# A change to a kernel

A Trainium2 kernel in raw Bass. Each change is traced through the code before it is run; then its result is given, and at the end why.

## The inputs

From the reference program:

~~~python
D_MODEL = 1024
BATCH = 1
SEQ = 256
DEPTH = 2
N_MIXERS = 2
Q_BLOCK = 128
ROPE_THETA = 10000.0
NORM_EPS = 1e-6
DIFF_HEAD_DIM = 64
DIFF_HEADS = D_MODEL // (2 * DIFF_HEAD_DIM)
DIFF_QK_WIDTH = DIFF_HEADS * 2 * DIFF_HEAD_DIM
DIFF_V_DIM = 2 * DIFF_HEAD_DIM
DIFF_V_WIDTH = DIFF_HEADS * DIFF_V_DIM
MLA_NOPE = 128
MLA_ROPE = 64
MLA_QK_DIM = MLA_NOPE + MLA_ROPE
MLA_V = 128
MLA_HEADS = D_MODEL // MLA_V
MLA_Q_LORA = 3 * D_MODEL // 8
MLA_KV_LORA = D_MODEL // 4
MLA_A_WIDTH = MLA_Q_LORA + MLA_KV_LORA + MLA_ROPE
N_GROUPS = 8
EXPERTS_PER_GROUP = 8
N_EXPERTS = N_GROUPS * EXPERTS_PER_GROUP
TOP_K = 2
EXPERT_FF = D_MODEL // 4
DEPTH_2 = 1
HEAD_DIM = 64
N_HEADS_SWA = D_MODEL // (2 * HEAD_DIM)
N_KV_SWA = max(1, N_HEADS_SWA // 4)
N_HEADS_FOX = D_MODEL // (2 * HEAD_DIM)
WINDOW = 128
BLOCK = 128
D_FF = ((8 * D_MODEL // 3 + 127) // 128) * 128
CONV_WIDTH = 3
EPS = 1e-6
NEG = -1e30
Q_A = N_HEADS_SWA * HEAD_DIM
KV_A = N_KV_SWA * HEAD_DIM
F_B = N_HEADS_FOX
def setup_inputs(seed=0):
    out = dict(first_inputs(seed))
    for name, value in second_inputs(seed + 1).items():
        if name != "x":
            out[name + "_2"] = value
    return out
def setup_inputs(seed=0):
    import zlib
    import numpy as np
    out = dict(_drawn_inputs(seed))
    spreads = {}
    factors = {'diff_lambda_k2': 4.106,
     'mla_q_a_norm': 5.603,
     'mla_kv_a_norm': 2.992,
     'mla_q_norm': 7.694,
     'mla_k_norm': 5.313,
     'moe_b_group': 3.882,
     'moe_b_expert': 3.93,
     'b_ada_2': 3.371,
     'g_attn_2': 7.717,
     'b_f_2': 3.42,
     'sinks_2': 170.309,
     'g_mlp_2': 4.803,
     'conv_b_2': 8.0}
    for name, (base, spread) in spreads.items():
        noise = np.random.default_rng([zlib.crc32(name.encode()), seed]).standard_normal(out[name].shape)
        drawn = base * np.exp(spread * noise) if base else spread * noise
        out[name] = __import__('jax').numpy.asarray(drawn.astype(out[name].dtype))
    for name, factor in factors.items():
        out[name] = (out[name] * factor).astype(out[name].dtype)
    return out
~~~

## The kernel

This version passes the check below. Parts that the changes do not touch are left out, as marked.

~~~python
import math
from contextlib import ExitStack
import numpy as np
import concourse.bass as bass
from concourse import mybir
ALU = mybir.AluOpType
ACT = mybir.ActivationFunctionType
F32 = mybir.dt.float32
I32 = mybir.dt.int32
AX = mybir.AxisListType.X
P = 128
S = 256
TT = S // P
D = 1024
# ... lines 15 to 33 left out
MLA_Q, MLA_KV, MLA_QK, NOPE = 384, 256, 192, 128
# ... lines 35 to 38 left out
SPAN = 3 * P
# ... lines 40 to 70 left out
    before = (np.arange(P)[:, None] < np.arange(P)[None, :]).astype(np.float32)
# ... lines 72 to 76 left out
def build(nc, t, out):
    with ExitStack() as ctx:
# ... lines 79 to 88 left out
        def shared(kind, total):
            if kind not in counted_up:
                counted_up[kind] = [ctx.enter_context(nc.semaphore(kind)), 0]
            signal = Signal(*counted_up[kind])
            counted_up[kind][1] += total
            return signal
        X = sb("X", [P, TT, D])
        hn = sb("hn", [P, TT, D])
# ... lines 97 to 102 left out
        stat = sb("stat", [P, 512])
# ... lines 104 to 108 left out
        ident, ones, before = at["ident"], at["ones"], at["before"]
# ... lines 110 to 138 left out
        bank = [ctx.enter_context(nc.psum_tensor(f"bank{i}", [P, NB], F32)) for i in range(8)]
# ... lines 140 to 180 left out
        def norm_stage(tile_ready, gain, shift=None, extra=(), late_root=False):
            st = Stage()
            squares, rooted = shared("norm_squares", TT), shared("norm_rooted", TT)
            scaled = shared("norm_scaled", 0 if late_root else TT)
            turned, out_v, out_a = shared("norm_turned", TT), shared("norm_out_v", TT), shared("norm_out_a", TT)
            ssq, rstd = stat[:, 0:TT], stat[:, 2:2 + TT]
            def square(act, tt):
                tile_ready(act, tt)
                nc.scalar.activation(hn[:, tt, :], X[:, tt, :], ACT.Square,
# ... lines 190 to 196 left out
            def scale(dve, tt):
                tile_ready(dve, tt)
                dve.wait_ge(*rooted(tt + 1))
                nc.vector.tensor_scalar(hn[:, tt, :], X[:, tt, :], rstd[:, tt:tt + 1], None,
                                        ALU.mult).then_inc(scaled.sem, 1)
            def turn(pe, tt):
# ... lines 203 to 206 left out
                rows = X if late_root else hn
# ... lines 208 to 211 left out
            def evac(eng, tt, scalar):
# ... lines 213 to 215 left out
                for k in range(4):
                    c = k + 4 * scalar
                    dst, ps = hT[:, c, tt * P:(tt + 1) * P], bank[4 + 2 * tt + scalar][:, k * P:(k + 1) * P]
                    if scalar:
                        i = nc.scalar.activation(dst, ps, ACT.Identity, scale=gain[:, c:c + 1],
                                                 bias=shift[:, c:c + 1] if shift is not None else 0.0)
                    elif shift is None:
                        i = nc.vector.tensor_scalar(dst, ps, gain[:, c:c + 1], None, ALU.mult)
                    else:
                        i = nc.vector.tensor_scalar(dst, ps, gain[:, c:c + 1], shift[:, c:c + 1], ALU.mult, ALU.add)
# ... lines 226 to 231 left out
            st.square, st.root, st.scale, st.turn, st.evac, st.tile = square, root, scale, turn, evac, tile
# ... lines 233 to 245 left out
        def close_vector(dve, products, norm):
            products.add(dve, 0, 0)
            products.add(dve, 0, 1)
            norm.scale(dve, 0)
# ... lines 250 to 252 left out
            norm.scale(dve, 1)
# ... lines 254 to 270 left out
        def out_stage(blocks, lhs, add_to):
            st = Stage()
            summed, added = shared("block_summed", 2), shared("block_added", 2 * TT)
# ... lines 274 to 296 left out
        def project_stage(name, ready, lhs, blocks, evac, fold=None, sbanks=(0, 1, 2, 3)):
            st = Stage()
            copied = shared("product_copied", TT * len(blocks))
            def ps(n, tt):
# ... lines 301 to 303 left out
            def tensor(pe):
                for n, (w, parts) in enumerate(blocks):
                    if n >= 2:
                        pe.wait_ge(*copied(2 * (n - 1)))
                    total = sum(p[2] for p in parts)
                    for tiles in ([(0,), (1,)] if n == 0 else [(0, 1)]):
# ... lines 310 to 312 left out
                        for u, view, cn, keep in parts:
                            unit_here(pe, u)
                            for tt in tiles:
                                for c in range(cn):
                                    i = nc.tensor.matmul(ps(n, tt)[:, 0:w], lhs(seen + c, tt), view(slot(u))[:, c, :],
# ... lines 318 to 324 left out
            for n, (w, parts) in enumerate(blocks):
# ... lines 326 to 333 left out
            def drain(eng):
                for n, (w, parts) in enumerate(blocks):
                    block_ready(eng, n)
                    for tt in range(TT):
                        evac(eng, n, tt, ps(n, tt)[:, 0:w]).then_inc(copied.sem, 1)
                    if fold:
                        fold(eng, n)
            st.tensor, st.drain, st.copied = tensor, drain, copied
# ... lines 342 to 356 left out
        def turn_stage(name, ready, jobs, scalar_only=False, fill_ready=None, bank0=4):
            st = Stage()
            fills = [jobs[i:i + 2] for i in range(0, len(jobs), 2)]
            by_scalar = [scalar_only or f % 2 == 1 for f in range(len(fills))]
            turned, out_v, out_a = (shared("turn_done", len(fills)), shared("turn_out_v", by_scalar.count(False)),
                                    shared("turn_out_a", by_scalar.count(True)))
            def left(eng, f):
                (eng.wait_ge(*(out_a if by_scalar[f] else out_v)(by_scalar[0:f + 1].count(by_scalar[f]))))
            def tensor(pe):
                ready(pe)
                for f, fill in enumerate(fills):
                    if f >= 2:
                        left(pe, f - 2)
                    if fill_ready:
                        fill_ready(pe, f)
                    for k, (src, w, dst, scale) in enumerate(fill):
                        for tt in range(TT):
                            i = nc.tensor.transpose(bank[bank0 + f % 2][0:w, k * S + tt * P:k * S + (tt + 1) * P],
                                                    src(tt), ident)
                    i.then_inc(turned.sem, 1)
            def evac(eng, scalar):
                for f, fill in enumerate(fills):
                    if by_scalar[f] != scalar:
                        continue
                    eng.wait_ge(*turned(f + 1))
                    for k, (src, w, dst, scale) in enumerate(fill):
                        ps = bank[bank0 + f % 2][0:w, k * S:(k + 1) * S]
                        if scalar and scale is not None:
                            i = nc.scalar.activation(dst, ps, ACT.Identity, scale=scale)
                        elif scalar:
                            i = nc.scalar.activation(dst, ps, ACT.Copy)
                        elif scale is not None:
                            i = nc.vector.tensor_scalar(dst, ps, scale, None, ALU.mult)
                        else:
                            i = nc.vector.tensor_copy(dst, ps)
                    i.then_inc((out_a if scalar else out_v).sem, 1)
            def vector(dve):
                evac(dve, False)
            def scalar(act):
                evac(act, True)
            def done(eng):
                eng.wait_ge(*out_v(by_scalar.count(False)))
                eng.wait_ge(*out_a(by_scalar.count(True)))
            st.tensor, st.vector, st.scalar, st.ready = tensor, vector, scalar, done
            return st
        SC = BC[:, 8192:8192 + 4 * SPAN].rearrange("p (b m s) -> p b m s", b=2, m=2)
        def attention_stage(name, ready, heads, scale, dv_w, bias, filler=None, mix=None, sink=False, squares=None):
# ... lines 404 to 406 left out
            scored, masked, maxed = (shared("head_scored", maps * n), shared("head_masked", maps * n),
                                     shared("head_maxed", n))
            exped, mixed, turned = (shared("head_exped", n), shared("head_mixed", n if mix else 0),
                                    shared("head_turned", n))
            copied, summed, stored = shared("head_copied", n), shared("head_summed", n), shared("head_stored", n)
            nmax = stat[:, 16:24].rearrange("p (b m t) -> p b m t", b=2, m=2)
            den = stat[:, 24:32].rearrange("p (b m t) -> p b m t", b=2, m=2)
            rden = stat[:, 32:40].rearrange("p (b m t) -> p b m t", b=2, m=2)
            dsink = stat[:, 40:44].rearrange("p (b t) -> p b t", b=2)
# ... lines 416 to 420 left out
            def tensor(pe):
                ready(pe)
                def score(h):
                    if h >= 2:
                        pe.wait_ge(*masked(maps * (h - 1)))
                    for m in range(maps):
                        ps = bank[(h % 2) * 2 + m]
                        pairs = heads[h][0][m]
                        for tt, (a, b) in enumerate(ranges):
                            for j, (q, k) in enumerate(pairs):
                                i = nc.tensor.matmul(ps[:, a:b], q(tt), k(0, b - a), start=(j == 0),
                                                     stop=(j == len(pairs) - 1))
                        i.then_inc(scored.sem, 1)
                def turn(h):
                    pe.wait_ge(*(mixed if mix else exped)(h + 1))
                    if h >= 2:
                        pe.wait_ge(*copied(h - 1))
# ... lines 438 to 441 left out
                def sum_v(h):
                    pe.wait_ge(*copied(h + 1))
                    if h >= obanks:
                        pe.wait_ge(*stored(h - obanks + 1))
                    ps = obank(h)
                    v = heads[h][1]
                    p = pT[:, h % 2, :]
                    nc.tensor.matmul(ps[:, 0, :], p[:, 0:P], v(0), start=True, stop=True)
                    nc.tensor.matmul(ps[:, 1, :], p[:, P:2 * P], v(0), start=True, stop=False)
                    nc.tensor.matmul(ps[:, 1, :], p[:, 2 * P:SPAN], v(1), start=False,
# ... lines 452 to 463 left out
            def vector(dve):
                def mask(h):
                    if h >= 2:
                        dve.wait_ge(*turned(h - 1))
                    for m in range(maps):
                        ps = bank[(h % 2) * 2 + m][:, 0:SPAN]
                        b = bias(h, dve)
                        dve.wait_ge(*scored(maps * h + m + 1))
                        nc.vector.scalar_tensor_tensor(out=SC[:, h % 2, m, :], in0=ps, scalar=scale, in1=b,
                                                       op0=ALU.mult, op1=ALU.add).then_inc(masked.sem, 1)
                    dve.wait_ge(*masked(maps * (h + 1)))
                    for m in range(maps):
                        for tt, (a, b) in enumerate(ranges):
# ... lines 477 to 483 left out
                def weigh(h):
# ... lines 485 to 491 left out
                    if mix:
# ... lines 493 to 495 left out
                        for tt, (a, b) in enumerate(ranges):
# ... lines 497 to 500 left out
                def store(h):
                    dve.wait_ge(*summed(h + 1))
                    ps = obank(h)
                    col = dv_w * heads[h][3]
                    for tt in range(TT):
                        i = nc.vector.tensor_scalar(heads[h][2](tt), ps[:, tt, col:col + dv_w],
# ... lines 507 to 516 left out
            def scalar(act):
                def exps(h):
                    act.wait_ge(*maxed(h + 1))
                    for m in range(maps):
                        for tt, (a, b) in enumerate(ranges):
# ... lines 522 to 529 left out
                def copy(h):
# ... lines 531 to 533 left out
                    nc.scalar.activation(pT[:, h % 2, :], bank[4 + h % 2][:, 0:SPAN], ACT.Copy).then_inc(copied.sem, 1)
# ... lines 535 to 552 left out
        def start_sync(sp):
# ... lines 554 to 568 left out
            for k, name in enumerate(("q1", "k1", "q2", "k2")):
# ... lines 570 to 577 left out
            ld(mla_gain[:, 5:6], t["mla_q_norm"][0:1, 0:NOPE].rearrange("a p -> p a"))
            ld(mla_gain[:, 6:7], t["mla_k_norm"][0:1, 0:NOPE].rearrange("a p -> p a"))
# ... lines 580 to 616 left out
        nsink = stat[:, 48:56]
        def fold_rope(which):
            for qk in range(2):
                g = BC[:, 384 + 64 * qk:448 + 64 * qk] if which == 0 else qk_gain[:, qk, NOPE:MLA_QK]
# ... lines 621 to 626 left out
        def setup_scalar(act):
# ... lines 628 to 630 left out
            nc.scalar.activation(csig, ccol, ACT.Exp, scale=-1.0).then_inc(lam_exp.sem, 1)
        def copy_qkv(eng, n, tt, ps):
            n1.have_root(eng)
            return nc.scalar.activation(qkv[:, tt, n * NB:(n + 1) * NB], ps, ACT.Copy, scale=n1.rstd[:, tt:tt + 1])
        p1_sq, p1_ss, p1_rs = shared("head_sq", 8), shared("head_ss", 8), shared("head_rs", 8)
        sq1 = hn[:, 0, :].rearrange("p (b n) -> p b n", b=2)
        rot1 = hn[:, 1, :].rearrange("p (b n) -> p b n", b=2)
        def square_qk(act, n):
            if n >= 4:
                return
            for tt in range(TT):
                j = 2 * n + tt
                act.wait_ge(*p1.copied(j + 1))
# ... lines 644 to 657 left out
        def rope_vector(dve):
            for n in range(4):
                for tt in range(TT):
# ... lines 661 to 663 left out
                    nc.vector.tensor_reduce(stat[:, 64 + 8 * (j % 2):72 + 8 * (j % 2)],
# ... lines 665 to 670 left out
                    r = stat[:, 80 + 8 * (j % 2):88 + 8 * (j % 2)].unsqueeze(2).broadcast_to([P, 8, ROT])
                    dv.done(nc.vector.tensor_tensor(x, t1, r, ALU.mult))
            nc.vector.tensor_copy(stat[:, 8:9], stat[:, 64:65]).then_inc(p1_qk.sem, 1)
        def rope_gpsimd(pool):
            for j in range(8):
                pool.wait_ge(*p1_ss(j + 1))
                a, b = 64 + 8 * (j % 2), 80 + 8 * (j % 2)
                po.done(nc.gpsimd.tensor_scalar(stat[:, 96:104], stat[:, a:a + 8], 1.0 / ROT, EPS, ALU.mult, ALU.add))
                nc.gpsimd.tensor_tensor(stat[:, b:b + 8], stat[:, 96:104], half[:, 0:8], ALU.pow).then_inc(p1_rs.sem, 1)
# ... lines 680 to 686 left out
        t1 = turn_stage("t1", t1_ready, jobs)
        class Conditioning:
            def __init__(self, g0, g1, heads, at_bank):
# ... lines 690 to 693 left out
                self.copied = shared("mod_copied", total)
                self.stored = shared("mod_stored", 16 * total)
# ... lines 696 to 700 left out
            def tensor(self, pe, h):
                for g, c, u in self.jobs[h]:
                    if c == 0 and g > self.g0:
                        pe.wait_ge(*self.copied(g - self.g0))
# ... lines 705 to 709 left out
            def scalar(self, act, h):
                for g, c, u in self.jobs[h]:
# ... lines 712 to 717 left out
                    nc.scalar.activation(modrow[:, :], self.bank[:, :], ACT.Copy).then_inc(self.copied.sem, 1)
                    act.wait_ge(*self.copied(j + 1))
                    act.dma_start(mod_dram[g * UNIT:(g + 1) * UNIT].rearrange("(q n) -> q n", q=4),
                                  modrow[0:P:32, :]).then_inc(self.stored.sem, 16)
            def bank_read(self, eng):
                eng.wait_ge(*self.copied(self.total))
# ... lines 724 to 726 left out
        def diff_head(h):
# ... lines 728 to 730 left out
            return ([part(0), part(1)], lambda kt: qkv[:, kt, 2 * D + h * P:2 * D + (h + 1) * P],
                    lambda tt: hn[:, tt, h * P:(h + 1) * P], 0)
        n_sq, n_rs, n_out = shared("sum_sq", 8), shared("sum_rs", 8), shared("sum_out", 4)
        sub_sq = BC[:, 9728:9728 + TT * P].rearrange("p (t d) -> p t d", t=TT)
        def a1_ready(pe):
            t1.ready(pe)
            pe.wait_ge(*set_up(1))
            pe.wait_ge(*p1.copied(12))
        def sub_squares(act, h):
            if h:
                act.wait_ge(*n_sq(h))
            for tt in range(TT):
                i = nc.scalar.activation(sub_sq[:, tt, :], hn[:, tt, h * P:(h + 1) * P], ACT.Square,
                                         accum_out=stat[:, 64 + 8 * tt + h:65 + 8 * tt + h])
# ... lines 745 to 747 left out
        def sub_vector(dve):
            o = hn[:, :, :].rearrange("p t (h d) -> p t h d", d=P)
            r = stat[:, 80:96].rearrange("p (t h) -> p t h", t=TT)
# ... lines 751 to 755 left out
        def sub_gpsimd(pool):
            for h in range(HEADS):
                pool.wait_ge(*n_sq(h + 1))
                ss = stat[:, 64 + h:80:8]
                po.done(nc.gpsimd.tensor_scalar(ss, ss, 1.0 / P, EPS, ALU.mult, ALU.add))
                nc.gpsimd.tensor_tensor(stat[:, 80 + h:96:8], ss, half[:, 0:TT], ALU.pow).then_inc(n_rs.sem, 1)
        def heads_turned(name, ready, scale=None, fill_ready=None):
            return turn_stage(name, ready, [(lambda tt, c=c: hn[:, tt, c * P:(c + 1) * P], P, hT[:, c, :], scale)
                                            for c in range(DC)], fill_ready=fill_ready)
        t2 = heads_turned("t2", a1.ready, subln, lambda pe, f: pe.wait_ge(*n_out(f + 1)))
        def add_x(tt, n, ps):
            xs = X[:, tt, n * NB:(n + 1) * NB]
            return nc.vector.tensor_tensor(xs, xs, ps, ALU.add)
# ... lines 769 to 771 left out
        def moe(layer, name, x_ready, x_free, filler, after_norm=None):
# ... lines 773 to 776 left out
            table_in, logits, gexp, gexp_in = (shared("table_in", 48), shared("logits", 1), shared("gexp", 2),
                                               shared("gexp_in", 1))
            picked, counted, ranked = shared("picked", 1), shared("counted", 1), shared("ranked", 1)
            rank_spread, ordered = shared("rank_spread", 1), shared("ordered", 1)
            diagonal, replicated, overflow = shared("diagonal", 1), shared("replicated", 1), shared("overflow", 1)
            one_hot, gathered = shared("one_hot", BLOCKS), shared("gathered", BLOCKS)
            tokens_v, tokens_a = shared("tokens_v", BLOCKS), shared("tokens_a", BLOCKS)
            exped, hid_ready, h_turned = (shared("gate_exped", BLOCKS), shared("hid_ready", BLOCKS),
                                          shared("hid_turned", BLOCKS))
            hT_ready, share_ready = shared("hidT_ready", BLOCKS), shared("share_ready", BLOCKS)
            hn_ready = shared("hn_ready", TT)
            rows_v, rows_a, last_share = shared("rows_v", BLOCKS), shared("rows_a", BLOCKS), shared("last_share", 1)
            VSTEPS = 7
            vstep = shared("block_step", VSTEPS * BLOCKS - 2)
            summed, added = shared("moe_summed", 4), shared("moe_added", 4)
# ... lines 792 to 819 left out
            tokens_by_channel = hn[:, :, :].rearrange("p t (c j) -> p t c j", c=DC)
# ... lines 821 to 835 left out
            restart = stat[:, 432:448]
# ... lines 837 to 855 left out
            def tensor(pe):
# ... lines 857 to 890 left out
                def gate_up(cap, weights):
                    for part in range(2):
                        ws = [u.rearrange("p (c f) -> p c f", c=DC) for u in weights[part]]
                        for c in range(DC):
                            for q, u in enumerate(ws):
# ... lines 896 to 903 left out
                def down(cap, weights):
                    ws = [u.rearrange("p (c n) -> p c n", c=2) for u in weights]
                    for nb in range(2):
                        for c in range(2):
                            for q, u in enumerate(ws):
# ... lines 909 to 1197 left out
            def scalar(act):
                for tt in range(TT):
                    act.wait_ge(*nrm.rooted(tt + 1))
                    nc.scalar.activation(tokens_by_channel[:, tt, :, :], X[:, tt, :].rearrange("p (j c) -> p c j", c=DC),
                                         ACT.Copy, scale=nrm.rstd[:, tt:tt + 1]).then_inc(hn_ready.sem, 1)
# ... lines 1203 to 1205 left out
                nc.scalar.activation(stat[:, 9:10], half[:, 0:1], ACT.Copy).then_inc(f_down.sem, 1)
                def tokens(b):
                    act.wait_ge(*gathered(b + 1))
                    for c in range(4, DC):
                        i = nc.scalar.activation(xg[:, c, :], TOKENS[1][:, (c - 4) * P:(c - 3) * P], ACT.Identity,
                                                 scale=gain[:, c:c + 1])
                    i.then_inc(tokens_a.sem, 1)
                def copy_hidden(rows):
                    return nc.scalar.activation(hidT[:, :, 0:rows],
                                                HID[:, 0:2 * P].rearrange("p (c n) -> p c n", c=2)[:, :, 0:rows], ACT.Copy)
                def block(b, m, kind, following, i=None):
                    act.wait_ge(*after_gates(m, kind))
                    nc.scalar.activation(eb[:, 0, :], GATE[:, 0:FF], ACT.Exp, scale=-1.0).then_inc(exped.sem, 1)
                    if i is None and b == 0:
                        filler.scalar(act, 7)
                    act.wait_ge(*h_turned(b + 1))
                    copy_hidden(P).then_inc(hT_ready.sem, 1)
                    if following is not None:
                        tokens(b + 1)
                    act.wait_ge(*after_down(m, kind))
                    nc.scalar.activation(yrow[:, NB:D], SIDE[1][:, :], ACT.Copy).then_inc(rows_a.sem, 1)
                tokens(0)
                first_blocks(block)
                with act.Fori(0, QUADS - 1) as i:
                    block(i + 3, i * 12 + 24, QUAD, QUAD, i)
                block(BLOCKS - 1, 3 * E - 12, QUAD, None)
                act.wait_ge(*overflow(1))
                over = act.value_load(over_i[0:1, 0:1], min_val=0, max_val=S)
                with act.If(over > 0):
                    with act.Fori(0, E * WINDOWS) as n:
                        act.wait_ge(*f_up(n + 1))
                        nc.scalar.activation(eb[0:CAP, 0, :], GATE[0:CAP, 0:FF], ACT.Exp, scale=-1.0).then_inc(f_exp.sem, 1)
                        act.wait_ge(*f_turned(n + 1))
                        copy_hidden(CAP).then_inc(f_hT.sem, 1)
            def sync(sp):
                def load(m, w, expert, i=None):
                    u = base + m
                    s, earlier = units[u][2], units[u][4]
                    if m < RING or i is not None or m >= RING + EXTRA:
                        sp.wait_ge(*unit_done(earlier + 1 if i is None else i * (12 * PER) + (earlier + 1)))
                    expert_src = w[bass.ds(expert, 1), :, :].rearrange("e (p c) n -> p (e c n)", p=P)
                    sp.dma_start(slot(u), expert_src).then_inc(unit_full[s].sem, 16)
                def load_block(m, kind, numbers, parts=(0, 1, 2), i=None):
                    n = kind.experts
                    for part in parts:
                        for q in range(n):
                            load(m + part * n + q, (gate_w, up_w, down_w)[part], numbers[q], i)
                def ordered_block(m, kind, place, i=None):
                    load_block(m, kind, [sp.value_load(order_i[0:1, bass.ds(place + q, 1)] if i is not None else
                                                       order_i[0:1, place + q:place + q + 1], min_val=0, max_val=E - 1)
                                         for q in range(kind.experts)], i=i)
                x_free(sp)
                load_block(12, PAIR, (4, 5), parts=(0, 1))
                load_block(0, QUAD, (0, 1, 2, 3))
                load_block(12, PAIR, (4, 5), parts=(2,))
                sp.wait_ge(*ordered(1))
                ordered_block(18, PAIR, 0)
                with sp.Fori(0, LOOPED) as i:
                    for j in range(PER):
                        ordered_block(24 + 12 * j, QUAD, i * 16 + (2 + 4 * j), i)
                for j in range(2):
                    ordered_block(3 * E - 24 + 12 * j, QUAD, SORTED - 8 + 4 * j)
            def gpsimd(pool):
                x_free(pool)
                pool.dma_start(router_w[:, :, 0:GROUPS],
                               t["moe_w_group"][layer].rearrange("(p c) n -> p c n", c=DC)).then_inc(table_in.sem, 16)
                pool.dma_start(router_w[:, :, GROUPS:],
                               t["moe_w_expert"][layer].rearrange("(p c) n -> p c n", c=DC)).then_inc(table_in.sem, 16)
                pool.dma_start(tables, later["experts"]).then_inc(table_in.sem, 16)
                nrm.root(pool)
                if after_norm:
                    after_norm(pool)
                pool.wait_ge(*overflow(1))
                pool.wait_ge(*rows_v(BLOCKS))
                over = pool.value_load(over_i[0:1, 0:1], min_val=0, max_val=S)
                with pool.If(over > 0):
                    with pool.Fori(0, E) as e:
                        pool.wait_ge(*f_down(e * WINDOWS + 1))
                        for k, w in enumerate((gate_w, up_w, down_w)):
                            pool.dma_start(f_weights[:, k * 2048:(k + 1) * 2048],
                                           w[bass.ds(e, 1), :, :].rearrange("e (p c) n -> p (e c n)", p=P)
                                           ).then_inc(f_full.sem, 16)
            def tile_done(eng, tt):
                eng.wait_ge(*added(2 * (tt + 1)))
            st.tensor, st.vector, st.scalar, st.gpsimd, st.sync = tensor, vector, scalar, gpsimd, sync
            st.product, st.add, st.ready = product, add, tile_done
            return st
        cond2 = Conditioning(1, 2, 8, 1)
        m1_base = len(units)
        m1 = moe(0, "m1", o1.ready, a1.ready, cond2)
        m1_units = (m1_base, m1_base + 3 * E)
        n2 = norm_stage(m1.ready, gains[:, 0, 1, :], late_root=True)
        A_WIDTH = MLA_Q + MLA_KV + ROT
        def copy_a(eng, n, tt, ps):
# ... lines 1300 to 1306 stand in the diff
            act.wait_ge(*pa.copied(2 * k + 2))
            for tt in range(TT):
                nc.scalar.activation(BC[:, k * 1024 + tt * 512:k * 1024 + tt * 512 + b - a], hn[:, tt, a:b], ACT.Square,
                                     accum_out=stat[:, 64 + 2 * k + tt:65 + 2 * k + tt]).then_inc(a_sq.sem, 1)
        pa = project_stage("pa", turned_tile(n2), hT_lhs, square_units(t["mla_w_a"][0], A_WIDTH), copy_a, latent_scalar)
        def latent_gpsimd(pool):
# ... lines 1313 to 1343 stand in the diff
        kv_src = t["mla_w_kvb"][0].rearrange("(p c) n -> p c n", c=2)
        kv_blocks = []
        for n in range(2):
            u = plan(lambda a: a.rearrange("p (c n) -> p c n", c=2), kv_src[:, :, n * 1024:(n + 1) * 1024])
            for hf in range(2):
                kv_blocks.append((NB, [(u, lambda a, hf=hf: a.rearrange("p (c n) -> p c n", c=2)[:, :, hf * NB:(hf + 1) * NB],
                                        2, hf == 0)]))
        def q_left(pe, tt):
            pe.wait_ge(*pq.copied(8))
        l_sq, l_ss, l_rs = shared("head_sq", 16), shared("head_ss", 16), shared("head_rs", 16)
        l_pe, l_qk = sem("l_pe"), sem("l_qk")
        l_items = [(x[:, tt, 2 * n:2 * n + 2, :], qk, tt) for qk, x in enumerate((q_l, k_l))
                   for n in range(4) for tt in range(TT)]
        L_HEADS = 2
        l_spare = (hn[:, :, :].rearrange("p t d -> p (t d)"), hT[:, :, :].rearrange("p c s -> p (c s)"))
        def l_squares(j):
            return l_spare[j % 2][:, 0:L_HEADS * MLA_QK].rearrange("p (h d) -> p h d", h=L_HEADS)
        def heads_scalar(act, items):
            for j in items:
                x, qk, tt = l_items[j]
                act.wait_ge(*l_pe(2))
                act.wait_ge(*(pkv if qk else pq).copied(j % 8 // 2 * 2 + 2))
                if j >= 2:
                    act.wait_ge(*l_ss(j - 1))
                nc.scalar.activation(l_squares(j), x, ACT.Square).then_inc(l_sq.sem, 1)
        pkv = project_stage("pkv", q_left, lambda c, tt: cT[:, 3 + c, tt * P:(tt + 1) * P], kv_blocks, copy_kv,
                            lambda act, n: heads_scalar(act, (8 + 2 * n, 9 + 2 * n)))
        def heads_gpsimd(pool):
            for j in range(len(l_items)):
                pool.wait_ge(*l_ss(j + 1))
                a, b, n = 64 + 8 * (j % 2), 80 + 8 * (j % 2), L_HEADS
                mean = stat[:, a + 32:a + 32 + n]
                po.done(nc.gpsimd.tensor_scalar(mean, stat[:, a:a + n], 1.0 / MLA_QK, EPS, ALU.mult, ALU.add))
                nc.gpsimd.tensor_tensor(stat[:, b:b + n], mean, half[:, 0:n], ALU.pow).then_inc(l_rs.sem, 1)
        def heads_vector(dve):
            for tt in range(TT):
                nc.vector.tensor_copy(k_l[:, tt, :, NOPE:], hn[:, tt, MLA_Q + MLA_KV:A_WIDTH].unsqueeze(1)
                                      .broadcast_to([P, HEADS, ROT])).then_inc(l_pe.sem, 1)
            dve.wait_ge(*l_pe(2))
            n = L_HEADS
            t1_, t2_ = (a[:, 1536:1536 + n * ROT].rearrange("p (h d) -> p h d", h=n) for a in l_spare)
            def sums(j):
                dve.wait_ge(*l_sq(j + 1))
                if j >= 2:
                    dve.wait_ge(*l_rs(j - 1))
                nc.vector.tensor_reduce(stat[:, 64 + 8 * (j % 2):64 + 8 * (j % 2) + n], l_squares(j), AX,
                                        ALU.add).then_inc(l_ss.sem, 1)
            for j, (x, qk, tt) in enumerate(l_items):
                if tt == 0:
                    sums(j)
                    sums(j + 1)
                rotate(dve, x[:, :, NOPE:], None, ROT, n, qk, tt, t1_, t2_)
                dve.wait_ge(*l_rs(j + 1))
                r = stat[:, 80 + 8 * (j % 2):80 + 8 * (j % 2) + n].unsqueeze(2)
                nc.vector.tensor_tensor(x[:, :, 0:NOPE], x[:, :, 0:NOPE], r.broadcast_to([P, n, NOPE]), ALU.mult)
                nc.vector.tensor_tensor(x[:, :, NOPE:], t1_, r.broadcast_to([P, n, ROT]),
                                        ALU.mult).then_inc(l_qk.sem, 1)
                dve.wait_ge(*l_qk(j + 1))
        nopeT = BC[:, 0:16 * S].rearrange("p (h k s) -> p h k s", h=HEADS, k=2)
        peT = BC[:, 16 * S:32 * S].rearrange("p (h k s) -> p h k s", h=HEADS, k=2)
        def l_turn(name, x, k, **how):
            jobs = []
            for h in range(HEADS):
                jobs.append((lambda tt, h=h: x[:, tt, h, 0:NOPE], P, nopeT[:, h, k, :], mla_gain[:, 5 + k:6 + k]))
                jobs.append((lambda tt, h=h: x[:, tt, h, NOPE:], ROT, peT[0:ROT, h, k, :], None))
            return turn_stage(name, lambda pe: pe.wait_ge(*l_qk(8 * k + 8)), jobs, **how)
        t4q = l_turn("t4q", q_l, 0, scalar_only=True)
        t4k = l_turn("t4k", k_l, 1, bank0=6)
        def rotary_zero_gpsimd(pool):
            m1.ready(pool, 1)
            pool.wait_ge(*n2.rooted(TT))
            nc.gpsimd.memset(BC[ROT:P, 16 * S:32 * S], 0.0).then_inc(pe_zeroed.sem, 1)
        def l_turned(pe):
            pe.wait_ge(*pe_zeroed(1))
            t4q.ready(pe)
            t4k.ready(pe)
        def latent_head(h):
            pairs = [(lambda tt, x=x: x[:, h, 0, tt * P:(tt + 1) * P], lambda k0, k1, x=x: x[:, h, 1, k0:k1])
                     for x in (nopeT, peT)]
            return ([pairs], lambda kt: v_l[:, kt, h, :], lambda tt: hn[:, tt, h * P:(h + 1) * P], 0)
# ... lines 1424 to 1432 left out
        b_cols = stat[:, 256:288].rearrange("p (k c) -> p k c", k=4)
        MOD = (0, 1, 3, 4)
        def conditioning_gpsimd(pool):
            cond3.ready(pool)
            for k, m in enumerate(MOD):
# ... lines 1438 to 1462 left out
        def copy_z(eng, n, tt, ps):
            return nc.scalar.activation(z[:, tt, z_at[n]:z_at[n] + ps.shape[1]], ps, ACT.Copy)
# ... lines 1465 to 1477 left out
        def channels_tensor(pe):
            for f, u in enumerate(turned_units):
                if f < 4:
                    pe.wait_ge(*pz.copied(4 if f < 2 else 6))
# ... lines 1482 to 1492 left out
        def channels_evac(eng, f):
            eng.wait_ge(*unit_done(turned_units[f] + 1))
            ps = bank[(2 + f) % 4]
            copy = (lambda dst, src: nc.scalar.activation(dst, src, ACT.Copy)) if f % 2 else nc.vector.tensor_copy
            pairs = ps[:, :].rearrange("p (j s) -> p j s", j=2)
            if f == 0:
                for kv in range(2):
                    for side in range(2):
                        i = copy(kT[side * ROT:(side + 1) * ROT, kv, :], ps[kv * ROT:(kv + 1) * ROT, 0:S])
# ... lines 1502 to 1512 left out
        fox = stat[:, 288:288 + 5 * TT * HEADS].rearrange("p (k t h) -> p k t h", k=5, t=TT)
# ... lines 1514 to 1524 left out
        def forget_vector(dve):
            dve.wait_ge(*pz.copied(2))
# ... lines 1527 to 1547 left out
        def forget_scalar(act):
            act.wait_ge(*fx(1))
            nc.scalar.activation(f_abs, f_abs, ACT.Exp, scale=-1.0).then_inc(fx_exp.sem, 1)
# ... lines 1551 to 1571 left out
        def z_ready(pe):
            pe.wait_ge(*q_zeroed(1))
            pe.wait_ge(*pz.copied(6))
# ... lines 1575 to 1577 left out
        def head3(h):
# ... lines 1579 to 1581 left out
            return ([[(lambda tt: qT[:, h, tt * P:(tt + 1) * P], lambda k_a, k_b: kT[:, k0, k_a:k_b])]],
                    lambda kt: z[:, kt, vc:vc + P], lambda tt: hn[:, tt, h * ROT:(h + 1) * ROT], side)
        bias_ready = sem("bias_ready")
        hbias = BC[:, 6656:6656 + 2 * SPAN].rearrange("p (b s) -> p b s", b=2)
        def bias_gpsimd(pool):
            pool.wait_ge(*fx_out(4))
            pool.wait_ge(*table3(48))
            for h in range(2 * HEADS):
# ... lines 1590 to 1597 left out
                for tt, (lo, hi) in enumerate([(0, P), (P, SPAN)]):
# ... lines 1599 to 1620 left out
        def gated(k):
            def add(tt, n, ps):
                xs = X[:, tt, n * NB:(n + 1) * NB]
                product = scratch[k][:, n * NB:(n + 1) * NB]
                dv.done(nc.vector.tensor_tensor(product, ps, gate_rows[k][:, n * NB:(n + 1) * NB], ALU.mult))
# ... lines 1626 to 1694 left out
        def mlp_scalar(act):
            for j in range(PAIRS):
                for h in range(2):
# ... lines 1698 to 1701 left out
                    nc.scalar.activation(raw[:, j % 2, h, :], bank[n % 4][:, :], ACT.Copy).then_inc(raw_copied.sem, 1)
                act.wait_ge(*g_conv(j + 1))
                nc.scalar.activation(ev, yv[:, 0, :, :], ACT.Exp, scale=-1.0).then_inc(g_exp.sem, 1)
        def mlp_vector(dve):
# ... lines 1706 to 1709 left out
            for j in range(PAIRS):
                for h in range(2):
# ... lines 1712 to 1725 left out
                    if h == 0:
                        dve.wait_ge(*raw_used(2 * j + 1))
                        nc.vector.tensor_copy(stat[:, 14:15], stat[:, 64:65]).then_inc(g_conv.sem, 1)
# ... lines 1729 to 1741 left out
        last_sq, last_rs, result = shared("sum_sq", 2), shared("sum_rs", 2), sem("result")
        def last_scalar(act):
            for tt in range(TT):
                act.wait_ge(*out_added(2 * tt + 2))
                nc.scalar.activation(hn[:, tt, :], X[:, tt, :], ACT.Square,
                                     accum_out=stat[:, tt:tt + 1]).then_inc(last_sq.sem, 1)
        def last_gpsimd(pool):
            for tt in range(TT):
                pool.wait_ge(*last_sq(tt + 1))
                r = stat[:, 2 + tt:3 + tt]
                po.done(nc.gpsimd.tensor_scalar(r, stat[:, tt:tt + 1], 1.0 / D, EPS, ALU.mult, ALU.add))
                nc.gpsimd.tensor_tensor(r, r, half[:, 0:1], ALU.pow).then_inc(last_rs.sem, 1)
        def last_scale(dve, tt):
            dve.wait_ge(*out_added(2 * tt + 2))
            dve.wait_ge(*last_rs(tt + 1))
            nc.vector.scalar_tensor_tensor(out=hn[:, tt, :], in0=X[:, tt, :], scalar=stat[:, 2 + tt:3 + tt], in1=g_fin,
# ... lines 1758 to 1761 left out
        def _(sp):
            def load(first, last):
                for u in range(first, last):
                    load_unit(sp, u)
            start_sync(sp)
            load(4, m1_units[0])
            m1.sync(sp)
            load(m1_units[1], m2_units[0])
            m2.sync(sp)
            load(m2_units[1], len(units))
            for tt in range(TT):
                sp.wait_ge(*result(tt + 1))
                sp.dma_start(out[0, tt * P:(tt + 1) * P, :], hn[:, tt, :]).then_inc(final_out.sem, 16)
            sp.wait_ge(*final_out(16 * TT))
        @block.gpsimd
        def _(pool):
            po.eng = pool
            po.done(nc.gpsimd.memset(half[:, :], -0.5))
            n1.root(pool)
            rope_gpsimd(pool)
            sub_gpsimd(pool)
            m1.gpsimd(pool)
            n2.root(pool)
            rotary_zero_gpsimd(pool)
            latent_gpsimd(pool)
            heads_gpsimd(pool)
            m2.gpsimd(pool)
            n3.root(pool)
            q_zero_gpsimd(pool)
            tables_gpsimd(pool)
            bias_gpsimd(pool)
            gate1_gpsimd(pool)
            n4.root(pool)
            gate2_gpsimd(pool)
            last_gpsimd(pool)
        @block.scalar
        def _(act):
            for tt in range(TT):
                n1.square(act, tt)
                n1.evac(act, tt, 1)
            setup_scalar(act)
            p1.drain(act)
            t1.scalar(act)
            a1.scalar(act)
            t2.scalar(act)
            close_scalar(act, m1.norm)
            m1.scalar(act)
            close_scalar(act, n2)
            pa.drain(act)
            t3.scalar(act)
            pq.drain(act)
            pkv.drain(act)
            t4q.scalar(act)
            t4k.scalar(act)
            a2.scalar(act)
            t5.scalar(act)
            close_scalar(act, m2.norm)
            m2.scalar(act)
            close_scalar(act, n3)
            pz.drain(act)
            forget_scalar(act)
            for f in (1, 3, 5):
                channels_evac(act, f)
            a3.scalar(act)
            t7.scalar(act)
            close_scalar(act, n4)
            mlp_scalar(act)
            last_scalar(act)
        @block.vector
        def _(dve):
            dv.eng = dve
            for tt in range(TT):
                n1.evac(dve, tt, 0)
            setup_vector(dve)
            rope_vector(dve)
            t1.vector(dve)
            a1.vector(dve)
            sub_vector(dve)
            t2.vector(dve)
            close_vector_late(dve, o1, m1.norm)
# ... lines 1842 to 1848 stand in the diff
            a2.vector(dve)
            t5.vector(dve)
            close_vector_late(dve, o2, m2.norm)
            m2.vector(dve)
            conditioning_vector(dve)
            close_vector(dve, m2, n3)
            forget_vector(dve)
            a3.vector(dve)
            t7.vector(dve)
            gate_vector(dve, 0)
            close_vector(dve, o3, n4)
            mlp_vector(dve)
        @block.tensor
        def _(pe):
            pe.wait_ge(*first(N_FIRST))
            n1.turn(pe, 0)
            p1.tensor(pe)
            t1.tensor(pe)
            a1.tensor(pe)
            t2.tensor(pe)
            t2.ready(pe)
            close_tensor(pe, o1, m1.norm)
            m1.tensor(pe)
            close_tensor_short(pe, m1, n2)
            pa.tensor(pe)
            t3.tensor(pe)
            pq.tensor(pe)
            pkv.tensor(pe)
            t4q.tensor(pe)
            t4k.tensor(pe)
            a2.tensor(pe)
            t5.tensor(pe)
            t5.ready(pe)
            close_tensor(pe, o2, m2.norm)
            m2.tensor(pe)
            close_tensor_short(pe, m2, n3)
            pz.tensor(pe)
            channels_tensor(pe)
            a3.tensor(pe)
            t7.tensor(pe)
            t7.ready(pe)
            close_tensor(pe, o3, n4)
            mlp_tensor(pe)
INPUTS = ["x", "attn_norm", "ffn_norm", "diff_w_in", "diff_q_norm", "diff_k_norm", "diff_lambda_q1",
          "diff_lambda_k1", "diff_lambda_q2", "diff_lambda_k2", "diff_subln", "diff_w_out", "mla_w_a",
          "mla_q_a_norm", "mla_kv_a_norm", "mla_w_qb", "mla_w_kvb", "mla_q_norm", "mla_k_norm", "mla_w_out",
          "moe_w_group", "moe_b_group", "moe_w_expert", "moe_b_expert", "moe_w_gate", "moe_w_up", "moe_w_down",
          "c_2", "w_ada_2", "b_ada_2", "g_attn_2", "w_in_2", "b_f_2", "sinks_2", "w_out_2", "g_mlp_2", "w_up_2",
          "conv_w_2", "conv_b_2", "w_down_2", "g_final_2"]
def kernel(**inputs):
    import concourse.bacc as bacc
    from concourse.bass_utils import run_bass_kernel_spmd
    nc = bacc.Bacc("TRN2", target_bir_lowering=False, num_devices=1)
    arrays, tensors = {}, {}
    for name in INPUTS:
        a = np.ascontiguousarray(inputs[name])
        arrays["in_" + name] = a
        tensors[name] = nc.dram_tensor("in_" + name, a.shape, mybir.dt.from_np(a.dtype), kind="ExternalInput").ap()
    arrays["in_constants"] = shape_constants()
    tensors["constants"] = nc.dram_tensor("in_constants", arrays["in_constants"].shape, F32,
                                          kind="ExternalInput").ap()
    out = nc.dram_tensor("out_0", (1, S, D), F32, kind="ExternalOutput").ap()
    build(nc, tensors, out)
    r = run_bass_kernel_spmd(nc, [arrays], core_ids=[0])
    return r.results[0]["out_0"]
~~~

## The check

Each version is built for the chip and then run in the instruction-level simulator with its race detector on. The run must end, and the outputs must be finite and agree with the reference within bounds. A version can fail by a data race, a semaphore race, a deadlock, NaN or inf, wrong values, a read of memory that it has not written, or a refusal by the build. The simulator fills memory that was never written with NaN and refuses most reads of bytes that still belong to an earlier tile.

## Change 1, to the kernel above

~~~diff
--- before.py
+++ after.py
@@ -1300,7 +1300,7 @@
             n2.have_root(eng)
             return nc.scalar.activation(hn[:, tt, n * NB:n * NB + ps.shape[1]], ps, ACT.Copy, scale=n2.rstd[:, tt:tt + 1])
         pe_zeroed = sem("pe_zeroed")
-        a_sq, a_rs, a_scaled = shared("sum_sq", 4), shared("sum_rs", 2), shared("sum_out", 2)
+        a_sq, a_rs = shared("sum_sq", 4), shared("sum_rs", 2)
         a_parts = [(0, MLA_Q), (MLA_Q, MLA_Q + MLA_KV)]
         def latent_scalar(act, k):
             a, b = a_parts[k]
@@ -1313,31 +1313,28 @@
             pool.wait_ge(*pe_zeroed(1))
             for k, (a, b) in enumerate(a_parts):
                 pool.wait_ge(*a_sq(2 * k + 2))
-                r = stat[:, 72 + 2 * k:74 + 2 * k]
+                r = stat[:, 448 + 2 * k:450 + 2 * k]
                 po.done(nc.gpsimd.tensor_scalar(r, stat[:, 64 + 2 * k:66 + 2 * k], 1.0 / (b - a), EPS, ALU.mult, ALU.add))
                 nc.gpsimd.tensor_tensor(r, r, half[:, 0:TT], ALU.pow).then_inc(a_rs.sem, 1)
-        def latent_vector(dve):
-            for k, (a, b) in enumerate(a_parts):
-                dve.wait_ge(*a_rs(k + 1))
-                for tt in range(TT):
-                    i = nc.vector.tensor_scalar(hn[:, tt, a:b], hn[:, tt, a:b], stat[:, 72 + 2 * k + tt:73 + 2 * k + tt],
-                                                None, ALU.mult)
-                i.then_inc(a_scaled.sem, 1)
         cT = BC[:, 8192:8192 + 5 * S].rearrange("p (c s) -> p c s", c=5)
-        t3 = turn_stage("t3", lambda pe: pe.wait_ge(*a_scaled(1)),
+        t3 = turn_stage("t3", lambda pe: pe.wait_ge(*pa.copied(2)),
                         [(lambda tt, c=c: hn[:, tt, c:MLA_Q:3], P, cT[:, c, :], mla_gain[:, c:c + 1]) for c in range(3)] +
                         [(lambda tt, c=c: hn[:, tt, MLA_Q + c:MLA_Q + MLA_KV:2], P, cT[:, 3 + c, :],
                           mla_gain[:, 3 + c:4 + c]) for c in range(2)],
-                        fill_ready=lambda pe, f: pe.wait_ge(*a_scaled(1 if f == 0 else 2)))
+                        fill_ready=lambda pe, f: pe.wait_ge(*pa.copied(2 if f == 0 else 4)))
         q_l = A[:, 0:3072].rearrange("p (t h d) -> p t h d", t=TT, h=HEADS)
         k_l = A[:, 3072:6144].rearrange("p (t h d) -> p t h d", t=TT, h=HEADS)
         v_l = A[:, 6144:8192].rearrange("p (t h d) -> p t h d", t=TT, h=HEADS)
         def copy_q(eng, n, tt, ps):
-            return nc.scalar.activation(q_l[:, tt, 2 * n:2 * n + 2, :], ps.rearrange("p (h d) -> p h d", h=2), ACT.Copy)
+            eng.wait_ge(*a_rs(1))
+            return nc.scalar.activation(q_l[:, tt, 2 * n:2 * n + 2, :], ps.rearrange("p (h d) -> p h d", h=2), ACT.Copy,
+                                        scale=stat[:, 448 + tt:449 + tt])
         def copy_kv(eng, n, tt, ps):
             kv = ps.rearrange("p (h d) -> p h d", h=2)
-            nc.scalar.activation(k_l[:, tt, 2 * n:2 * n + 2, 0:NOPE], kv[:, :, 0:NOPE], ACT.Copy)
-            return nc.scalar.activation(v_l[:, tt, 2 * n:2 * n + 2, :], kv[:, :, NOPE:], ACT.Copy)
+            eng.wait_ge(*a_rs(2))
+            r = stat[:, 450 + tt:451 + tt]
+            nc.scalar.activation(k_l[:, tt, 2 * n:2 * n + 2, 0:NOPE], kv[:, :, 0:NOPE], ACT.Copy, scale=r)
+            return nc.scalar.activation(v_l[:, tt, 2 * n:2 * n + 2, :], kv[:, :, NOPE:], ACT.Copy, scale=r)
         pq = project_stage("pq", lambda pe, tt: t3.ready(pe), lambda c, tt: cT[:, c, tt * P:(tt + 1) * P],
                            square_units(t["mla_w_qb"][0], 1536, kc=3, per=3, nb=2 * MLA_QK), copy_q,
                            lambda act, n: heads_scalar(act, (2 * n, 2 * n + 1)))
@@ -1842,7 +1839,6 @@
             m1.vector(dve)
             close_vector_late(dve, m1, n2)
             fold_rope(1)
-            latent_vector(dve)
             t3.vector(dve)
             heads_vector(dve)
             t4k.vector(dve)
~~~

### Trace

1. The diff in order.
   - `a_scaled` (kind `sum_out`, 2 counts) goes; `a_sq` and `a_rs` stay.
   - `latent_gpsimd`: `r` moves from stat 72:76 to stat 448:452.
   - `latent_vector` goes: a DVE in-place scaling of hn columns 0:640, its `a_rs` waits and its increments.
   - `t3`: ready and fill waits become `pa.copied(2)` and `pa.copied(4)`. It uses banks 4 and 5, hn as source and cT = BC 8192:9472 as destination.
   - `copy_q`: waits `a_rs(1)`, scale stat 448+tt, writes q_l.
   - `copy_kv`: waits `a_rs(2)`, scale stat 450+tt, writes k_l and v_l.
   - The DVE stream drops `latent_vector(dve)`.

2. Algebra. The old path computed ((a·r)·gain)·W, with r one number per token. After the change, t3 transposes raw a, its evacuation multiplies by the per-channel `mla_gain`, the matmul contracts channels, and the result has tokens on partitions. `scale=stat[:, 448 + tt:449 + tt]` is one number per token, so it commutes with the contraction. The q product contracts chunks 0..2 only (a columns 0:384, k=0, divisor 384). The kv product uses `cT[:, 3 + c, ...]` (columns 384:640, k=1, divisor 256). The constants pair as 448/449 with q and 450/451 with kv. Both k_l nope and v_l get r. The rotary part of k comes from hn 640:704, which `latent_vector` never touched since a_parts end at 640. The values agree up to rounding.

3. Do the head norms see scaled values? `heads_scalar` squares x after `copied(j % 8 // 2 * 2 + 2)`, and `copied` is incremented by the activation that applies the scale. In `copy_kv` the k_l write is issued before the returned v_l write that carries the increment. Both are on ScalarE, whose queue the Trainium skill's PSUM page calls strict FIFO. The squares reading k_l are also ScalarE work, issued behind the wait on that increment.

4. Is hn written when t3 reads it? A_WIDTH = 704, taken as NB = 512 then 192. Two tiles per block give copied 1,2 for columns 0:512 and 3,4 for 512:704. Fill 0 is jobs 0 and 1, both inside 0:384: `copied(2)` covers them. Fill 1 is job 2 (0:384) and job 3 (384:640): `copied(4)` covers 512:640. Fill 2 is job 4, also at 4. While fill 0 reads 0:384, ScalarE may write 512:704 and square 0:384; those are disjoint writes and shared reads. This closes.

5. Banks 4 and 5. n2's turn used banks 4..7 and its evacuation reads them. `pa` is built with `turned_tile(n2)` as ready and handles tiles (0,) and (1,) in block 0. `turned_tile` itself is not printed, but the evacuated hT tile is pa's lhs, so its reads must precede pa's matmuls. t3 follows those matmuls on TensorE and further waits `copied(2)`, a product of both tiles. Fill 2 reuses bank 4 after `left(pe, 0)`. No new collision appears.

6. The lost DVE waits. `latent_vector` gave DVE a_rs(1) and a_rs(2), hence a_sq(4), pa.copied(4) and pe_zeroed.
   - `heads_vector` first reads hn 640:704. DVE is past `t3.vector`, whose fill 2 waits `turned(3)`; TensorE raised that after `pa.copied(4)`. The read is covered.
   - The cT write by DVE after `turned(1)` can now overlap Pool's memset of BC[64:128, 4096:8192]. The cT range starts at 8192: disjoint. The squares sit in BC 0:2048: also disjoint.
   - Is older Pool work on BC or A from m1 still running? `copy_a` calls `n2.have_root(eng)`, and `n2.root(pool)` follows `m1.gpsimd(pool)`, including its `value_load`. Thus pa.copied is behind it.
   - peT/nopeT use is later, and `l_turned` waits pe_zeroed itself.

7. Scratch reuse of hn. `l_squares(0)` overwrites hn flat 0:384, source of t3's transposes. It runs after `pq.copied(2)`, itself after pq matmuls that wait `t3.ready`. t1_ is hn flat 1536:1664, that is tile 1 columns 512:640, read by t3 and by the k=1 square. DVE writes it after `l_sq`, which ScalarE raises after that square and after t3's outcome. k_l's rotary source at 640:704 lies beyond. No overwrite comes early.

8. The stat columns. Is Pool's input 64:68 overwritten before Pool reads it? `sums(0)` writes 64:66, `sums(1)` writes 72:74, widths of 2. `sums(0)` waits `l_sq(1)`, raised by ScalarE after `pq.copied(2)`, whose copies waited `a_rs(1)`: Pool has read 64:66. Columns 66:68, which Pool needs for k=1, are never touched by sums. The old home 72:74 would have been hit by `sums(1)`: with only q's first blocks copied, later copies still need r. The new home avoids that. heads_gpsimd writes 80:82, 88:90, 96:98 and 104:106, all away from 448:452.

9. Who else owns 448:452? `stat` has 512 columns, so it is in bounds. `restart` ends at 448 exclusive; b_cols is 256:288 and fox 288:368. Lines 821 to 835 and others are left out, so another user inside m1 or m2 cannot be excluded. In time, `m1.vector` ends before n2 and pa, and m2's work comes after a2, which needs q_l, k_l and v_l and so the scaled copies. Only a long-lived value there would suffer; none is printed.

10. Waits for progress. ScalarE in `pa.drain` does block 0, squares k=0 (a_sq 2), block 1, squares k=1 (a_sq 4). Pool waits pe_zeroed (its own memset), then a_sq(2) and a_sq(4), and raises a_rs 1 and 2 with nothing from t3 or pq needed. ScalarE then does t3's fill 1 after `turned(2)`, and `copy_q` on a_rs(1): reachable. First trip n=0: two copies, then heads_scalar(0,1) needing l_pe(2), which DVE raises after t3.vector. Item 2 needs l_ss(1) from `sums(0)`, already possible. In pkv the first `copy_kv` waits a_rs(2), raised long before. Last trip n=3: copied(8), items 14 and 15. No circle forms.

11. Semaphore counts. `sum_rs` has base 8 after n_rs, so a_rs waits are 9 and 10, raised by Pool only; sub_gpsimd's 8 increments precede in Pool order. `sum_out` loses 2 in the total and 2 increments together, so any later base stays aligned. The wait on `product_copied` by TensorE is on a count raised by ScalarE's drains in order, as pq's matmuls also rely on. No count can be met by a different stage, since later drains need t3.

12. Legality. ScalarE reads PSUM and takes a [P,1] SBUF scale; the skill page on ScalarE says per-partition pointer scales are provided. `copy_a` has the same Copy-with-scale form, and the four new r columns are written by Pool before `a_rs` is raised. Repeated waits already satisfied only cost time.

13. Weighing. No fault follows from the printed lines. The riskiest new access is the late ScalarE read of stat 448:452 across pq and pkv, closed by `eng.wait_ge(*a_rs(1))` and `eng.wait_ge(*a_rs(2))` and by sums and heads_gpsimd staying below column 106; the remainder is an unseen owner of those columns. The forecast is a pass.

Verdict before the run: it passes the check (chance of passing: 88 in 100).

### Result

The version passed the check. It also gave the right result on a Trainium2 chip.

## Why change 1 passed

A near version failed with a data race:

~~~text
RaceCondition: Single-core race (core 0)
READ(stat) without proper synchronization with prior op WRITE(stat) which is DVE instruction #558, but this READ is only synchronized with DVE instructions through #556.
Prior Instruction I-3878 : DVE TensorReduce wait:S[head_sq]>=10 out=[dt.float32@stat_set+72:[[512, 128], [1, 2]]] in=[dt.float32@hT_set:[[2048, 128], [192, 2], [1, 192]]] op=AluOpType.add axis=AxisListType.X  update:S[head_ss]++1
[cut]
~~~

From that version to this one:

~~~diff
--- before.py
+++ after.py
@@ -1314,5 +1314,5 @@
             for k, (a, b) in enumerate(a_parts):
                 pool.wait_ge(*a_sq(2 * k + 2))
-                r = stat[:, 72 + 2 * k:74 + 2 * k]
+                r = stat[:, 448 + 2 * k:450 + 2 * k]
                 po.done(nc.gpsimd.tensor_scalar(r, stat[:, 64 + 2 * k:66 + 2 * k], 1.0 / (b - a), EPS, ALU.mult, ALU.add))
                 nc.gpsimd.tensor_tensor(r, r, half[:, 0:TT], ALU.pow).then_inc(a_rs.sem, 1)
@@ -1329,9 +1329,9 @@
             eng.wait_ge(*a_rs(1))
             return nc.scalar.activation(q_l[:, tt, 2 * n:2 * n + 2, :], ps.rearrange("p (h d) -> p h d", h=2), ACT.Copy,
-                                        scale=stat[:, 72 + tt:73 + tt])
+                                        scale=stat[:, 448 + tt:449 + tt])
         def copy_kv(eng, n, tt, ps):
             kv = ps.rearrange("p (h d) -> p h d", h=2)
             eng.wait_ge(*a_rs(2))
-            r = stat[:, 74 + tt:75 + tt]
+            r = stat[:, 450 + tt:451 + tt]
             nc.scalar.activation(k_l[:, tt, 2 * n:2 * n + 2, 0:NOPE], kv[:, :, 0:NOPE], ACT.Copy, scale=r)
             return nc.scalar.activation(v_l[:, tt, 2 * n:2 * n + 2, :], kv[:, :, NOPE:], ACT.Copy, scale=r)
~~~

In change 1 ScalarE keeps reading the latent scales through every `pq` and `pkv` block, because `copy_q` and `copy_kv` replaced the early DVE scaling. Meanwhile `sums(j)` starts once the first `pq` block is squared, and for odd j writes `stat[:, 72:74]`.

The line that keeps this right is `r = stat[:, 448 + 2 * k:450 + 2 * k]`, with matching reads at 448+tt and 450+tt. The sums write only 64:66 and 72:74, and `heads_gpsimd` stays below column 106.

The near version kept q's scale at 72:74. Its message names a DVE TensorReduce writing `stat_set+72`, two columns, from `hT_set`, waiting `head_sq`>=10. With `p1_sq` taking 8 counts, that is `l_sq(2)`, so it is `sums(1)`. The reader is not named. It is likely `copy_q` at n=1, which waits `unit_done` and `a_rs(1)` but nothing after that reduction: the message puts it in step with DVE only through #556, while the write is #558.

In the kernel before the change, 72:74 was safe: `latent_vector` was the reader, on DVE, ahead of `heads_vector`, and `a_scaled` held back t3 and so `l_sq`. The rule, that a reused buffer needs its last reader ordered before the next write, is inferred from the message and the kernel.

The trace in hindsight. Step 8 decided it: it found that 72:74 "would have been hit by `sums(1)`" while later copies still need r, exactly the near version's race. Recounted: `sum_rs` waits 9 and 10, `sums` widths 2, Pool writes 80:82, 88:90, 96:98 and 104:106, cT 8192:9472. Step 9 left open an unseen owner of 448:452; the race-checked pass and the right chip result settle that for these runs. Step 5 leaned on the unprinted `turned_tile`, and step 6 on `have_root`, whose body is left out; the simulator pass found no race there.

To carry over. When a scaling is moved from an early in-place pass to a later evacuation on another engine, recheck the scale's scratch columns against every writer that can now run before the last late read, including writers in the next stage.
